# Decoder block: gated delta mixing, conformer convolution, Winograd feed-forward, RMS norm

A Trainium2 kernel in Tile, and a series of changes to it. Each change is traced through the code, then its result is given.

Python code emits one instruction stream per engine under `tc.manual_schedule(engines=ENGINES)`, while `Flow` models the engine clocks to decide when a generator task emits its next instructions. Weights arrive by DMA in `raw` and `uraw` tiles, and each 512-column piece is split into a rounded `hi` and a remainder `lo`, queued in `pieces`. The pieces are consumed by `mm3`, three matmuls per product that accumulate in PSUM banks. The up-projection forms seven Winograd products per tile of outputs from `XB` and `XT`, which `up_out` recombines. The gated result goes through the DRAM scratch `scr_a` and returns as split pairs `dhl` for the down-projection in two chunks, and Tile's slots and semaphores order every producer and consumer.

## The inputs

The reference program's inputs, by name, type and shape:

~~~text
x: float32 [1, 512, 2048]
mix_norm_g: float32 [1, 2048]
w_in: float32 [1, 2048, 5136]
conv_dw_w: float32 [1, 31, 1024]
conv_dw_b: float32 [1, 1024]
conv_ln_g: float32 [1, 1024]
conv_ln_b: float32 [1, 1024]
conv_pw_w: float32 [1, 1024, 1024]
conv_pw_b: float32 [1, 1024]
gdn_conv_w: float32 [1, 4, 2048]
gdn_a_log: float32 [1, 8]
gdn_dt_bias: float32 [1, 8]
gdn_norm_g: float32 [1, 128]
w_out: float32 [1, 2048, 2048]
ffn_norm_g: float32 [1, 2048]
w_up: float32 [1, 2048, 11264]
ffn_conv_w: float32 [1, 3, 5632]
ffn_conv_b: float32 [1, 5632]
w_down: float32 [1, 5632, 2048]
final_norm_g: float32 [2048]
~~~

## The kernel

This version passes the check below. Parts that the changes do not touch are left out, as marked.

~~~python
import heapq
from collections import Counter, deque
from contextlib import ExitStack
import numpy as np
import concourse.bacc as _bacc
import concourse.bass as bass
import concourse.tile as tile
from concourse import mybir
from concourse._compat import with_exitstack
from concourse.bass_utils import run_bass_kernel_spmd
F32 = mybir.dt.float32
BF16 = mybir.dt.bfloat16
F32R = mybir.dt.float32r
AF = mybir.ActivationFunctionType
ALU = mybir.AluOpType
AX = mybir.AxisListType
P = 128
T = 512
NB = 4
D = 2048
KT = D // P
CH = 1024
NC = CH // P
NH = 8
NG = 4
DFF = 5632
NF = DFF // P
CHUNKS = 2
FC = NF // CHUNKS
FP = -(-FC // 4)
EPS = 1e-6
TAPS = 31
ORDER = [
    ("a", 0), ("a", 1), ("q", 0), ("v", 0), ("v", 1), ("a", 2), ("q", 1), ("v", 2), ("v", 3), ("a", 3), ("a", 4),
    ("q", 2), ("v", 4), ("v", 5), ("z", 0), ("z", 1), ("a", 5), ("q", 3), ("v", 6), ("v", 7), ("z", 2), ("z", 3),
    ("a", 6), ("z", 4), ("z", 5), ("z", 6), ("z", 7), ("a", 7),
]
KH = KT // 2
PAIRS = [m for j in range(KH) for m in (j, j + KH)]
D_PRE, D_LEFT, D_RIGHT = 8, 38, 24
SPLIT_TILES = 1
BA_LAG = 3
WARM = 12
ENGINES = {getattr(mybir.EngineType, n) for n in ("PE", "DVE", "Activation", "Pool", "SP")}
COLS = [
    ("mix_g", KT), ("ffn_g", KT), ("fin_g", KT),
    ("dw_w", NC * TAPS), ("dw_b", NC), ("ln_g", NC), ("ln_b", NC), ("pw_b", NC),
    ("qkv_w", 16 * 4), ("norm_g", 1), ("fc_w", NF * 3), ("fc_b", NF),
    ("a_log", NH), ("dt_bias", NH),
]
OFF = {}
NP_ = 0
# ... lines 53 to 55 left out
CONSTS = [("ident", P), ("upper", P), ("strict", P), ("ones", P), ("m32", 64), ("sel", 16)]
COFF = {}
NCST = 0
# ... lines 59 to 62 left out
    def __init__(self):
        self.done = False
        self.waiters = []
class Engine:
    def __init__(self, flow, name, eng):
        self.flow = flow
        self.name = name
        self.eng = eng
    def __getattr__(self, op):
        f = getattr(self.eng, op)
        def call(*args, **kw):
            names = ("out", "in_") if op in ("copy", "dma_start", "tensor_copy") else ("out",)
            kw.update(zip(names, args))
            args = args[len(names) :]
            out = kw["out"]
            ins = [v for k, v in kw.items() if k != "out" and hasattr(v, "tensor")]
            ins += [v for v in args if hasattr(v, "tensor")]
            self.flow.account(self.name, op, out, ins, kw)
            if op in ("memset", "iota"):
                return f(out, *args)
            return f(**kw) if not args else f(out, *args, **{k: v for k, v in kw.items() if k != "out"})
        return call
class Flow:
    SEM = 0.14
    LEAD = 0.5
    MARGIN = 0.5
    EARLY = 0.0
    def __init__(self, nc):
        self.clock = {"pe": 0.0, "dve": 0.0, "act": 0.0, "pool": 0.0, "sp": 0.0, "hw": 0.0, "dma": 0.0}
        self.ready, self.last, self.avail, self.rings = {}, {}, {}, {}
        self.heap, self.seq = [], 0
# ... lines 94 to 100 left out
        self.vector = Engine(self, "dve", nc.vector)
        self.scalar = Engine(self, "act", nc.scalar)
        self.gpsimd = Engine(self, "pool", nc.gpsimd)
        self.sync = Engine(self, "sp", nc.sync)
    @property
    def now(self):
        return self.clock["pe"]
    def tile(self, pool, shape, dt, tag, bufs, name):
        t = pool.tile(list(shape), dt, tag=tag, bufs=bufs, name=name)
        ring = self.rings.setdefault((id(pool), tag), [])
        key = self.key(t)
        if len(ring) == bufs:
            old = min((n for n in ring if n in self.freed), key=lambda n: self.last.get(n, 0.0), default=ring[0])
            ring.remove(old)
            self.avail[key] = self.last.get(old, 0.0)
        ring.append(key)
        return t
    def key(self, ap):
        n = ap.tensor.name
        return n if not n.startswith(("scr_d", "scr_n", "scr_o", "scr_y", "scr_a", "scr_x", "x2")) else (n, ap.offset)
    def account(self, eng, op, out, ins, kw):
        c = self.clock
        ko, ki = self.key(out), [self.key(i) for i in ins]
        start = c[eng]
        for k in ki if op == "dma_start" else ki + [ko]:
            r, e = self.ready.get(k, (0.0, None))
            start = max(start, r + self.SEM * (not (e == eng == "pe")) + 0.05 * (e == "pe" != eng))
        start = max(start, self.avail.get(ko, 0.0) + self.SEM)
        if op == "dma_start":
            size = out.nbytes if hasattr(out, "nbytes") else 0
            size = int(np.prod(out.shape)) * 4
            if eng == "pool":
                c["pool"] = go = start + 1.08
            else:
                c[eng] = start
                c["hw"] = go = max(start, c["hw"]) + 0.45
            run = size / 360e3 * (2.0 if int(out.shape[-1]) * 4 < 512 else 1.0)
            c["dma"] = max(go + 0.65, c["dma"]) + run
            end = c["dma"] + 1.0
        else:
            n = int(np.prod(out.shape[1:]))
            ni = max([n] + [int(np.prod(i.shape[1:])) for i in ins]) if op in ("tensor_reduce", "bn_stats") else n
            if eng == "pe":
                rhs = kw.get("rhs", kw.get("identity"))
                cols = int(np.prod(rhs.shape[1:]))
                floor = 0.025
                if op == "transpose":
                    rate = 2
                elif rhs.dtype == F32:
                    rate, floor = 4, int(np.prod(kw["lhsT"].shape[1:])) / 600.0
                else:
                    rate, floor = 1, (cols + 32) / 2400.0
                dur = max(cols * rate / 2400.0, floor) + (0.0025 if rate > 1 else 0.0)
                if start - c["pe"] > 0.05:
                    self.stall += start - c["pe"]
                    self.log.append((round(c["pe"], 1), round(start - c["pe"], 2), str(ko)))
            elif eng == "act":
                ps = any(k.split("_")[0] in PSUM_NAMES for k in ki if isinstance(k, str))
                aps = sum(hasattr(kw.get(a), "tensor") for a in ("scale", "bias"))
                dur = n / 1200.0 + (0.051 if ps else 0.093) + 0.093 * aps
                f = kw.get("func")
                if f in (AF.Silu, AF.Exp, AF.Sigmoid) and f != self.table:
                    self.table = f
                    dur += 1.28
            elif eng == "dve":
                ap_scalar = op == "scalar_tensor_tensor" or hasattr(kw.get("scalar1"), "tensor")
                dur = (ni + (124 if ap_scalar else 66)) / 960.0
            else:
                dur = 0.96 if kw.get("op") == ALU.pow else n * (0.0009 if op == "memset" else 0.002) + 0.03
            end = c[eng] = start + dur
        self.ready[ko] = (end, eng if op != "dma_start" else None)
        for k in ki + [ko]:
            self.last[k] = max(self.last.get(k, 0.0), end)
    def spawn(self, gen, delay=0.0, event=None):
        ev = event or Event()
        self._push(self.now + delay, gen, ev)
        return ev
    def _push(self, t, gen, ev):
        heapq.heappush(self.heap, (t, self.seq, gen, ev))
        self.seq += 1
    def finish(self, ev):
        ev.done = True
        for w in ev.waiters:
            w[0] -= 1
            if w[0] == 0:
                self._push(self.now, w[1], w[2])
    def when(self, aps, early):
        t = 0.0
        for ap in aps:
            r, e = self.ready.get(self.key(ap), (0.0, None))
            t = max(t, r + self.SEM + 0.05 * (e == "pe"))
        return t - self.EARLY if early else t + self.MARGIN
    def run(self):
        while self.heap and self.heap[0][0] <= self.now:
            _, _, gen, ev = heapq.heappop(self.heap)
            while True:
# ... lines 197 to 226 left out
    def job(self, gen, front=False):
        (self.jobs.appendleft if front else self.jobs.append)([gen, 0.0])
    def tick(self):
        self.run()
        self.pump()
    def idle(self, cond):
        while not cond():
            t = self.now + 0.2
            if not self.jobs and self.heap:
                t = max(t, self.heap[0][0])
            elif not self.jobs:
                raise RuntimeError("nothing left to wait for")
            self.stall += t - self.now
            self.log.append((round(self.now, 1), round(t - self.now, 2), "idle"))
            self.clock["pe"] = t
            self.tick()
    def drain(self, events):
        self.idle(lambda: all(e.done for e in events))
    def settle(self, n):
        self.idle(lambda: len(self.jobs) <= n)
    def matmul(self, out, lhsT, rhs, start=True, stop=True):
        self.tensor.matmul(out=out, lhsT=lhsT, rhs=rhs, start=start, stop=stop)
    def transpose(self, out, in_, identity):
        self.tensor.transpose(out=out, in_=in_, identity=identity)
def N(*aps):
    return aps, False
def S(*aps):
    return aps, True
PSUM_NAMES = {
# ... lines 256 to 259 left out
def tile_trunk(ctx: ExitStack, tc: tile.TileContext, xT, w_k, w_ba, w_m, pw, w_out, w_up, w_down, par_d, cst_d, out):
    nc = tc.nc
    fl = Flow(nc)
    V, ACT, POOL, SP = fl.vector, fl.scalar, fl.gpsimd, fl.sync
    ctx.enter_context(tc.manual_schedule(engines=ENGINES))
    cpool = ctx.enter_context(tc.tile_pool(name="const", bufs=1))
    wpool = ctx.enter_context(tc.tile_pool(name="wts", bufs=1))
    actx, a2ctx, cctx, gctx = [ExitStack() for _ in range(4)]
    apools = [
        c.enter_context(tc.tile_pool(name=n, bufs=1, side="right", reuse_waits="tile"))
        for c, n in ((actx, "acts1"), (a2ctx, "acts2"))]
    bpool = cctx.enter_context(tc.tile_pool(name="conf", bufs=1, side="right"))
    gpool = gctx.enter_context(tc.tile_pool(name="gdn", bufs=1))
    acc_ps = ctx.enter_context(tc.tile_pool(name="acc_ps", bufs=1, space=bass.MemoryType.PSUM))
    misc_ps = ctx.enter_context(tc.tile_pool(name="misc_ps", bufs=1, space=bass.MemoryType.PSUM))
    dram = ctx.enter_context(tc.tile_pool(name="scratch", bufs=1, space=bass.MemoryType.DRAM))
    uid = [0]
    def nm(s):
        uid[0] += 1
        return f"{s}_{uid[0]}"
    def A(name, second=False):
        return fl.tile(apools[second], [P, T], F32R, "a", KT, nm(name))
    G_BUFS = {"kk": 8, "cv": 4, "qs": 2, "vb": 4, "qkd": 3, "qkm": 1, "o": 2, "oT": 1, "nL": 2, "s3": 3}
    C_BUFS = {"u": 5, "ca": 2, "cf": 3, "y": 1}
    def B(tag, name, dt=F32, shape=(P, T)):
        if tag in C_BUFS:
            return fl.tile(bpool, shape, dt, tag, C_BUFS[tag], nm(name))
        return fl.tile(gpool, shape, dt, tag, G_BUFS[tag], nm(name))
    def DE(name, shape):
        return fl.tile(gpool, shape, F32, "DE", 4, nm(name))
    def acc(name="acc"):
        fl.idle(lambda: fl.live["acc"] < 4)
        fl.live["acc"] += 1
        t = fl.tile(acc_ps, [P, T], F32, "acc", 4, nm(name))
        owner[t.tensor.name] = "acc"
        return t
    def misc(name="misc"):
        return fl.tile(misc_ps, [P, T], F32, "misc", 4, nm(name))
    def sm(name, cols, bufs=2, rows=P, pool=None):
        return fl.tile(pool or gpool, [rows, cols], F32, name, bufs, nm(name))
    owner = {}
    def alloc(tag, name, shape):
        fl.live[tag] += 1
        if tag == "misc":
            t = misc(name)
        elif tag == "acc":
            t = fl.tile(acc_ps, [P, T], F32, "acc", 4, nm(name))
        elif tag == "DE":
            t = DE(name, shape)
        elif tag == "s3":
            t = B(tag, name, shape=(P, 256))
        else:
            t = B(tag, name)
        owner[t.tensor.name] = tag
        return t
    def room(tag):
        return {"misc": 4, "acc": 4, "DE": 4, **G_BUFS, **C_BUFS}[tag] - fl.live[tag]
    queues = {}
    def turn(tag, n):
        q = queues.setdefault(tag, deque())
        me = object()
        q.append(me)
        while q[0] is not me or room(tag) < n:
            yield 0.2
        q.popleft()
    def G(tag, name, shape=None):
        yield from turn(tag, 1)
        return alloc(tag, name, shape)
    def G2(tag, *names):
        yield from turn(tag, len(names))
        return [alloc(tag, n, None) for n in names]
    def free(*tiles):
        for t in tiles:
            fl.live[owner.pop(t.tensor.name)] -= 1
            fl.freed.add(t.tensor.name)
    par = cpool.tile([P, NP_ - KT], F32, name="par")
    mix_g = cpool.tile([P, KT], F32, name="mix_g")
    cst = cpool.tile([P, NCST], F32, name="cst")
    ACT.dma_start(mix_g, par_d[:, 0:KT])
    def pc(n, i=0, w=1):
        return par[:, OFF[n] - KT + i : OFF[n] - KT + i + w]
    def cc(n, w):
        return cst[:, COFF[n] : COFF[n] + w]
# ... lines 343 to 348 left out
    mhalf = cpool.tile([P, 32], F32, name="mhalf")
# ... lines 350 to 352 left out
    wz = cpool.tile([P, T], BF16, name="wz")
# ... lines 354 to 357 left out
    def b4(ap):
        return ap.unsqueeze(1).to_broadcast([P, NB, P])
    def b4s(ap):
        return ap.unsqueeze(2).to_broadcast([P, NB, P])
    def v4(ap):
        return ap.rearrange("p (b c) -> p b c", b=NB)
    def blk(b):
        return slice(b * P, (b + 1) * P)
    def rsqrt_pow(src, cols, name, pool=None):
        r = sm(name, max(cols, NB), bufs=4, pool=pool)[:, 0:cols]
        POOL.tensor_tensor(out=r, in0=src, in1=mhalf[:, 0:cols], op=ALU.pow)
        return r
# ... lines 370 to 372 left out
    def load_next():
        i = len(raws)
        if i < (len(plan) if up_done else up_at + 3):
            src, n, step = plan[i]
            raw = fl.tile(wpool, [P, 1024], F32, "raw", 3, nm("wraw"))
            for o in range(0, n, n if i else step):
                e = o + (n if i else step)
                SP.dma_start(raw[:, o:e], src[:, o:e])
            raws.append(raw)
    def split_piece():
        i, o = nsplit
        if i >= len(plan):
            return
        if i == up_at + 2:
            have = len(pieces)
            for _ in up:
                if len(pieces) > have:
                    return
                yield
            nsplit[:] = [i + 1, 0]
            i, o = nsplit
        n, step = plan[i][1:]
        w = min(step, n - o)
        src = raws[i][:, o : o + w]
        if i >= len(plan) - 3 * SPLIT_TILES:
            hi, lo = DT("whi"), DT("wlo")
        else:
            hi = fl.tile(wpool, [P, 512], F32R, "hi", 4, nm("whi"))
            lo = fl.tile(wpool, [P, 512], F32R, "lo", 4, nm("wlo"))
        ACT.copy(out=hi[:, :w], in_=src)
        yield
        V.tensor_tensor(out=lo[:, :w], in0=src, in1=hi[:, :w].bitcast(F32), op=ALU.subtract)
        pieces.append((hi, lo))
        if o + w < n:
            nsplit[1] = o + w
        else:
            nsplit[:] = [i + 1, 0]
            load_next()
    def mm3(ps, whi, wlo, xhi, xlo, first, last):
        fl.matmul(ps, lhsT=whi, rhs=xhi, start=first, stop=False)
        fl.matmul(ps, lhsT=whi, rhs=xlo, start=False, stop=False)
        fl.matmul(ps, lhsT=wlo, rhs=xhi, start=False, stop=last)
        fl.tick()
    def mtile(xs, release=None):
        ps = acc()
        n = len(xs)
        k = 0
        while k < n:
            hi, lo = pieces.popleft()
            step = split_piece()
            for j in range(min(4, n - k, 8 - k % 8)):
                if xs[k] is None:
                    fl.idle(lambda: xs[k] is not None)
                sl = blk(j)
                mm3(ps, hi[:, sl], lo[:, sl], xs[k][0], xs[k][1], k == 0, k == n - 1)
                next(step, None)
                k += 1
                if release:
                    release(k - 1)
            for _ in step:
                pass
        return ps
# ... lines 435 to 453 left out
    def plan_tile(src, n):
        for o in range(0, n, 1024):
            plan.append((src[:, o : min(o + 1024, n)], min(1024, n - o), 512))
# ... lines 457 to 472 left out
    def split_scaled(src, g, name, alloc):
        hi = alloc(name + "h")
        lo = alloc(name + "l")
        ACT.activation(out=hi, in_=src, func=AF.Copy, scale=g)
        V.scalar_tensor_tensor(out=lo, in0=src, scalar=g, in1=hi.bitcast(F32), op0=ALU.mult, op1=ALU.subtract)
        return hi, lo
    def split_plain(src, name):
        hi = A(name + "h", True)
        lo = A(name + "l", True)
        ACT.copy(out=hi, in_=src)
        V.tensor_tensor(out=lo, in0=src, in1=hi.bitcast(F32), op=ALU.subtract)
        return hi, lo
    def add_square(src, total, alloc):
        if total is None:
            total = alloc("sqsum")
            ACT.activation(out=total, in_=src, func=AF.Square)
        else:
            sq = alloc("sq")
            ACT.activation(out=sq, in_=src, func=AF.Square)
            V.tensor_tensor(out=total, in0=total, in1=sq, op=ALU.add)
        return total
    def rms_rows(parts, blocks):
        yield N(*parts)
        ps = yield from G("misc", "stat")
        for b in blocks:
            for i, t in enumerate(parts):
                fl.matmul(
                    ps[:, b : b + 1], lhsT=t[:, blk(b)], rhs=ones[:, 0:1], start=i == 0, stop=i == len(parts) - 1)
        n, b0 = len(blocks), blocks[0]
        ms = sm("ms", NB, pool=cpool)
        V.tensor_scalar(out=ms[:, 0:n], in0=ps[:, b0 : b0 + n], scalar1=1.0 / D, scalar2=EPS, op0=ALU.mult, op1=ALU.add)
        free(ps)
        r = rsqrt_pow(ms[:, 0:n], n, "rstd", cpool)
        yield N(r)
        ps2 = yield from G("misc", "statb")
        for i in range(n):
            fl.matmul(ps2[:, blk(i)], lhsT=r[:, i : i + 1].to_broadcast([P, P]), rhs=ident)
        return r, ps2
    def rms_stats(total, bcast):
        r, ps2 = yield from rms_rows([total], range(NB))
        ACT.copy(out=bcast, in_=ps2)
        free(ps2)
        return r
    def rstd_tile(name):
        return fl.tile(cpool, [P, T], F32, "rstdb", 1, name)
    rstd_bc = rstd_tile("rstd1_bc")
    scr_n = dram.tile([NH * NB, P, P], F32, name="scr_n")
    scr_d = dram.tile([NH, P, T], F32, name="scr_d")
    scr_y = dram.tile([NC, P, T], F32, name="scr_y")
    scr_o = dram.tile([NH, P, T], F32, name="scr_o")
    scr_x = dram.tile([KT, P, T], F32, name="scr_x")
    scr_a = dram.tile([NF, P, T], F32, name="scr_a")
    scr_s, scr_t, scr_e = [dram.tile([NH * NB, P, 32], F32, name=n) for n in ("scr_s", "scr_t", "scr_e")]
    def nrows(h):
        return scr_n[h * NB : (h + 1) * NB].rearrange("b i j -> i b j")
    xg = []
    total = None
    k_ps = [acc() for _ in range(3)]
    ba_ps = alloc("misc", "ba", None)
    baw = B("cv", "baw")
    bah = [DE("bah", (P, 8, P)) for _ in range(2)]
    xtmp = lambda name: B("kk" if name == "x" else "vb", name)
    plan_all()
    up_at = len(plan) - 3 - CHUNKS * KT * 3
    xts = []
    def load_x():
        xs = B("kk", "x")
        SP.dma_start(xs, xT[len(xts)])
        xts.append(xs)
    def split_ba():
        POOL.memset(baw[:, KT * 16 :], 0.0)
        zpad = baw[:, KT * 16 : KT * 16 + 96].unsqueeze(1).to_broadcast([P, 8, 96])
        for i in range(2):
            src = baw[:, i * 128 : (i + 1) * 128].rearrange("p (k c) -> p k c", k=8)
            ACT.copy(out=bah[i][:, :, 0:16].bitcast(F32R), in_=src)
            V.tensor_tensor(out=bah[i][:, :, 16:32].bitcast(F32R), in0=src, in1=bah[i][:, :, 0:16], op=ALU.subtract)
            V.tensor_copy(bah[i][:, :, 32:P].bitcast(F32R), zpad)
    def ba_product(k):
        bw = bah[k // 8][:, k % 8, :].bitcast(F32R)
        fl.matmul(ba_ps, lhsT=bw, rhs=xg[k][0], start=k == 0, stop=False)
        fl.matmul(ba_ps, lhsT=bw, rhs=xg[k][1], start=False, stop=k == KT - 1)
# ... lines 554 to 590 left out
    gt = {n: gpool.tile([P, w], F32, name=n) for n, w in (
        ("beta", 32), ("nbeta", 32), ("graw", 32), ("ea", NH), ("eg", 96), ("nbeg", 32), ("baT", 64))}
    beta, nbeta, graw, ea, eg, nbeg = [gt[n] for n in ("beta", "nbeta", "graw", "ea", "eg", "nbeg")]
    graw_h, graw_l = [gpool.tile([P, 32], F32R, name=n) for n in ("graw_h", "graw_l")]
    upper_r = gpool.tile([P, P], F32R, name="upper_r")
# ... lines 596 to 680 left out
    def inv_norm(sq, mul, name):
        yield S(sq)
        a = sm("l2a", NB)
        V.tensor_reduce(out=a, in_=v4(sq), op=ALU.add, axis=AX.X)
        V.tensor_scalar(out=a, in0=a, scalar1=EPS, scalar2=mul, op0=ALU.add, op1=ALU.mult)
        return rsqrt_pow(a, NB, name)
    def transpose4(src):
        yield N(src)
        ps = yield from G("misc", "tr")
        for b in range(NB):
            fl.transpose(out=ps[:, blk(b)], in_=src[:, blk(b)], identity=ident)
        return ps
# ... lines 693 to 762 left out
    def dec_out(g, decs):
        for i in range(2):
            tp3 = yield from transpose4(decs[i])
            yield S(tp3)
            ACT.copy(out=decs[i], in_=tp3)
            SP.dma_start(scr_d[2 * g + i], decs[i])
            free(tp3, decs[i])
    def inversion(chains):
        POOL.memset(ti_, 0.0)
        POOL.memset(ti_.rearrange("p i j -> p (i j)")[:, 0 : 1024 : 33], 1.0)
        yield chains
        yield S(ls)
        fl.job(inversion_steps(), True)
# ... lines 776 to 787 left out
    def store_inverse():
        yield S(ti_)
        SP.dma_start(flat(scr_t), ti_.rearrange("p i j -> p (i j)"))
        ACT.copy(out=ls, in_=ti_.rearrange("p i j -> p j i"))
        SP.dma_start(flat(scr_e), ls.rearrange("p i j -> p (i j)"))
        fl.live["DE"] -= 2
# ... lines 794 to 889 left out
    def v_task(h, ps):
        vs = yield from conv_silu(ps, 8 + h, "v")
        tp = yield from transpose4(vs)
        free(vs)
        t = yield from G("vb", "vb")
        yield S(tp)
        V.tensor_tensor(out=v4(t), in0=v4(tp), in1=b4s(beta[:, h * NB : (h + 1) * NB]), op=ALU.mult)
        free(tp)
        vb[h] = t
# ... lines 899 to 1069 left out
    def in_done(k):
        if k < KH:
            fl.live["a"] -= 2
    def in_tile():
        left[0] -= 1
        return mtile(xg, None if left[0] else in_done)
# ... lines 1076 to 1105 left out
    opool = octx.enter_context(tc.tile_pool(name="mix", bufs=1, reuse_waits="tile"))
    yhl = [None] * NC
    def y_task(c):
        yield [ln_ev[c]]
        yield S(scr_y[c])
        y = B("cf", "yr")
        SP.dma_start(y, scr_y[c])
        yield S(y)
        yhl[c] = split_plain(y, "y")
    y_ev = [fl.spawn(y_task(c)) for c in range(NC)]
    for m in PAIRS:
        t = fl.tile(opool, [P, T], F32, "xo", 4, nm("xo"))
        SP.dma_start(t, xT[m])
        ps = mtile(obhl)
        V.tensor_tensor(out=t, in0=t, in1=ps, op=ALU.add)
        free(ps)
        SP.dma_start(scr_x[m], t)
    fl.drain(y_ev)
    ahl = []
    for m in range(NC):
        ps = mtile(yhl)
        hi, lo = A("ah"), A("al")
        ACT.activation(out=hi, in_=ps, func=AF.Identity, bias=pc("pw_b", m))
        V.scalar_tensor_tensor(
            out=lo, in0=ps, scalar=pc("pw_b", m), in1=hi.bitcast(F32), op0=ALU.add, op1=ALU.subtract)
        free(ps)
        ahl.append((hi, lo))
# ... lines 1133 to 1135 left out
    xpool = xctx.enter_context(tc.tile_pool(name="operands", bufs=1, reuse_waits="tile"))
    tpool = tctx.enter_context(tc.tile_pool(name="halves", bufs=1, side="right", reuse_waits="tile"))
    XT = [fl.tile(xpool, [P, 4, T], F32R, "xt", KH, nm("xt")) for _ in range(KH)]
    XB = [fl.tile(xpool, [P, 3, T], F32R, "xb", KH, nm("xb")) for _ in range(KH)]
    HT = T // 2
    def v2(ap):
        return ap.rearrange("p (a b) -> p a b", b=HT)
    def operands(j, xa, xb):
        h = fl.tile(tpool, [P, 2 * T], F32, "h", 2, nm("h"))
        for i, x in enumerate((xa, xb)):
            ACT.activation(out=h[:, i * T : (i + 1) * T], in_=x, func=AF.Copy, scale=pc("ffn_g", j + i * KH))
        fl.live["xv"] -= 2
        yield S(h)
        d = fl.tile(tpool, [P, 2 * T], F32, "d", 2, nm("d"))
        b, xt = XB[j], XT[j]
        ACT.copy(out=b[:, 0, 0:HT], in_=h[:, 0:HT])
        ACT.copy(out=b[:, 1:3, 0:HT], in_=v2(h[:, T:]))
        V.tensor_tensor(
            out=v2(d[:, 0:T]), in0=h.rearrange("p (a b) -> p a b", b=T)[:, :, HT:T], in1=v2(h[:, 0:T]),
            op=ALU.subtract)
        yield S(b)
        V.tensor_tensor(out=b[:, 0, HT:T], in0=h[:, 0:HT], in1=b[:, 0, 0:HT].bitcast(F32), op=ALU.subtract)
        V.tensor_tensor(out=d[:, T : T + HT], in0=h[:, T + HT :], in1=d[:, 0:HT], op=ALU.subtract)
        V.tensor_tensor(out=b[:, 1:3, HT:T], in0=v2(h[:, T:]), in1=b[:, 1:3, 0:HT].bitcast(F32), op=ALU.subtract)
        V.tensor_tensor(out=d[:, T + HT :], in0=h[:, T : T + HT], in1=d[:, T : T + HT], op=ALU.subtract)
        yield S(d)
        ACT.copy(out=xt[:, :, 0:HT], in_=v2(d))
        yield S(xt)
        V.tensor_tensor(out=xt[:, :, HT:T], in0=v2(d), in1=xt[:, :, 0:HT].bitcast(F32), op=ALU.subtract)
    xvs = []
    def load_xv():
        if len(xvs) < KT:
            fl.idle(lambda: fl.live["xv"] < 6)
            fl.live["xv"] += 1
            xvs.append(fl.tile(tpool, [P, T], F32, "xv", 6, nm("xv")))
            SP.dma_start(xvs[-1], scr_x[PAIRS[len(xvs) - 1]])
    def S2(name):
        pool, bufs = (xpool, 1) if name == "sqsum" else (tpool, 2)
        return fl.tile(pool, [P, T], F32, name, bufs, nm(name))
    load_xv()
    total = None
    op_ev = []
    for i, m in enumerate(PAIRS):
        load_xv()
        ps = mtile(ahl)
        t = xvs[i]
        V.tensor_tensor(out=t, in0=t, in1=ps, op=ALU.add)
        free(ps)
        SP.dma_start(scr_x[m], t)
        total = add_square(t, total, S2)
        if i % 2:
            op_ev.append(fl.spawn(operands(i // 2, xvs[i - 1], t)))
    rstd2 = rstd_tile("rstd2_bc")
    fl.drain(op_ev)
    fl.spawn(rms_stats(total, rstd2))
    tctx.close()
    actx.close()
    dpre = ctx.enter_context(tc.tile_pool(name="down0", bufs=1, side="right", reuse_waits="tile"))
    upool = uctx.enter_context(tc.tile_pool(name="up", bufs=1, side="right", reuse_waits="tile"))
    dpools = [(dpre, D_PRE)]
    def U(tag, bufs, w=T, dt=F32):
        return fl.tile(upool, [P, w], dt, tag, bufs, nm(tag))
    def up_products():
        blocks = {}
        def load(f, *names):
            for n in names:
                if f == NF:
                    if n in (11, 22):
                        up_done.append(True)
                        load_next()
                    continue
                i, j = n // 10 - 1, n % 10 - 1
                if n in (11, 22):
                    t = fl.tile(wpool, [P, 1024], F32, "raw", 3, nm("wraw"))
                else:
                    t = U("uraw", 3, 1024)
                SP.dma_start(t, w_up[2 * f + i][:, j * 1024 : (j + 1) * 1024])
                blocks[f, n] = t
        pend = deque()
        def cast(t, o):
            if o:
                hi, lo = U("uhi", 4, 512, F32R), U("ulo", 4, 512, F32R)
            else:
                hi, lo = [fl.tile(wpool, [P, 512], F32R, n, 4, nm("w" + n)) for n in ("hi", "lo")]
            src = t[:, o * 512 : o * 512 + 512]
            ACT.copy(out=hi, in_=src)
            pend.append((src, hi, lo))
        def low():
            src, hi, lo = pend.popleft()
            V.tensor_tensor(out=lo, in0=src, in1=hi.bitcast(F32), op=ALU.subtract)
            pieces.append((hi, lo))
        def combine(out, a, b, op=ALU.subtract):
            V.tensor_tensor(out=out, in0=a, in1=b, op=op)
        blocks.update({(0, n): raws[up_at + i] for i, n in enumerate((11, 22, 12))})
        load(0, 21)
        def steps(f, a11, a22, a12, a21):
            def start():
                load(f + 1, 21)
                if f:
                    load(f + 1, 11)
            def s2():
                combine(a22, a22, a11)
                load(f + 1, 22 if f else 11)
            return [
                (a11, start, None), (a22, None, lambda: combine(a22, a21, a22, ALU.add)),
                (a12, lambda: combine(a21, a11, a21), None), (a22, None, s2),
                (a21, lambda: combine(a12, a12, a22), lambda: load(f + 1, 12)),
                (a22, None, None if f else lambda: load(1, 22)), (a12, None, None)]
        then = None
        for f in range(NF):
            units = steps(f, *[blocks.pop((f, n)) for n in (11, 22, 12, 21)])
            if f == 0:
                units[0][1]()
                units[1][2]()
                yield
                units = units[2:]
            for t, *acts in units:
                for o in (0, 1):
                    cast(t, o)
                    yield
                    if len(pend) > 1:
                        low()
                    if then:
                        then()
                        yield
                    then = acts[o]
        low()
        load_next()
    up = up_products()
    def refill(depth):
        while len(pieces) < depth:
            yield from split_piece()
    def bank(tag, name):
        fl.idle(lambda: room(tag) > 0)
        return alloc(tag, name, None)
    def up_out(f, s1, bx, by, bz, bv, ev2, ev3, ev4):
        yield [ev2]
        yield S(bv)
        g = U("g", 2, 2 * T)
        V.tensor_tensor(out=g[:, 0:HT], in0=s1, in1=bv[:, 0:HT], op=ALU.add)
        free(bv)
        yield [ev3]
        yield S(bx)
        s2 = U("s2", 2, HT)
        V.tensor_tensor(out=s2, in0=s1, in1=bx[:, HT:T], op=ALU.add)
        free(bx)
        yield S(s2)
        u = U("u34", 2)
        V.tensor_tensor(out=v2(u), in0=s2.unsqueeze(1).to_broadcast([P, 2, HT]), in1=v2(by), op=ALU.add)
        V.tensor_tensor(out=g[:, T + HT :], in0=u[:, HT:T], in1=by[:, 0:HT], op=ALU.add)
        free(by)
        yield [ev4]
        yield S(bz)
        V.tensor_tensor(out=g[:, HT : T + HT], in0=u, in1=bz, op=ALU.add)
        free(bz)
        raw = U("fg", 2)
        V.tensor_tensor(out=raw, in0=g[:, 0:T], in1=rstd2, op=ALU.mult)
        yield S(raw)
        a = U("fa", 2)
        ACT.activation(out=a, in_=raw, func=AF.Identity, scale=pc("fc_w", f * 3 + 2), bias=pc("fc_b", f))
        yield S(a)
        for s in (1, 2):
            V.scalar_tensor_tensor(
                out=a[:, s:], in0=raw[:, : T - s], scalar=pc("fc_w", f * 3 + 2 - s), in1=a[:, s:],
                op0=ALU.mult, op1=ALU.add)
        yield S(a)
        ACT.activation(out=a, in_=a, func=AF.Silu)
        yield S(a)
        V.tensor_tensor(out=a, in0=a, in1=g[:, T:], op=ALU.mult)
        yield S(a)
        SP.dma_start(scr_a[f], a)
    dhl = [None] * NF
    def DT(name):
        for pool, n in dpools:
            if fl.live[id(pool)] < n:
                fl.live[id(pool)] += 1
                t = fl.tile(pool, [P, T], F32R, "d", n, nm(name))
                owner[t.tensor.name] = id(pool)
                return t
    def d_room():
        return sum(n - fl.live[id(pool)] for pool, n in dpools)
    def act_split(f, hi, lo):
        yield S(lo)
        ACT.copy(out=hi, in_=lo.bitcast(F32))
        yield S(hi)
        V.tensor_tensor(out=lo, in0=lo.bitcast(F32), in1=hi.bitcast(F32), op=ALU.subtract)
        dhl[f] = (hi, lo)
    def act_loads(fs):
        for f in fs:
            while d_room() < 2:
                yield 0.2
            yield [out_ev[f]]
            yield S(scr_a[f])
            hi, lo = DT("dh"), DT("dl")
            SP.dma_start(lo.bitcast(F32), scr_a[f])
            fl.spawn(act_split(f, hi, lo))
    out_ev = []
    for f in range(NF):
        bx, by = bank("acc", "bx"), bank("acc", "by")
        bz, bv = bank("misc", "bz"), bank("misc", "bv")
        ev2, ev3, ev4 = Event(), Event(), Event()
        if f == NF - 1:
            early = fl.spawn(act_loads(range(D_PRE // 2)))
        for n, (b, c, x) in enumerate((
                (bx, 0, [t[:, 0] for t in XB]), (bz, HT, [t[:, 3] for t in XT]), (bv, 0, [t[:, 1] for t in XB]),
                (by, 0, [t[:, 0] for t in XT]), (by, HT, [t[:, 1] for t in XT]), (bx, HT, [t[:, 2] for t in XT]),
                (bz, 0, [t[:, 2] for t in XB]))):
            for k in range(KH):
                if k % 4 == 0:
                    hi, lo = pieces.popleft()
                    step = refill(3 if f == NF - 1 and n > 3 else 6)
                sl = blk(k % 4)
                mm3(
                    b[:, c : c + HT], hi[:, sl], lo[:, sl], x[k][:, 0:HT], x[k][:, HT:T],
                    k == 0, k == KH - 1)
                next(step, None)
                if k % 4 == 3:
                    for _ in step:
                        pass
            if n == 0:
                s1 = U("s1", 2, HT)
                ACT.copy(out=s1, in_=bx[:, 0:HT])
                out_ev.append(fl.spawn(up_out(f, s1, bx, by, bz, bv, ev2, ev3, ev4)))
            elif n == 2:
                fl.finish(ev2)
            elif n == 5:
                fl.finish(ev3)
            elif n == 6:
                fl.finish(ev4)
    fl.drain([early])
    xctx.close()
    dleft = ctx.enter_context(tc.tile_pool(name="down1", bufs=1, reuse_waits="tile"))
    x2g = [dleft.tile([P, 4, T], F32, tag="x2", bufs=KT // 4, name=nm("x2")) for _ in range(KT // 4)]
    x2 = [x2g[m // 4][:, m % 4, :] for m in range(KT)]
    dpools.append((dleft, D_LEFT))
    def second_half():
        yield [*out_ev]
        uctx.close()
        dpools.append((ctx.enter_context(tc.tile_pool(name="down2", bufs=1, side="right", reuse_waits="tile")), D_RIGHT))
        lpool.append(dpools[-1][0])
    lpool = []
    def L(name):
        return fl.tile(lpool[0], [P, T], F32, "lt", 4, nm(name))
    def d_free(f):
        free(*dhl[f])
    fl.spawn(second_half())
    fl.spawn(act_loads(range(D_PRE // 2, NF)))
    class View:
        def __init__(self, c):
            self.c = c
        def __len__(self):
            return FC
        def __getitem__(self, k):
            return dhl[self.c * FC + k]
    def load_x2(m):
        if m < KT:
            SP.dma_start(x2[m], scr_x[m])
    def down_add(m, ps, ts):
        t = L("dt")
        V.tensor_tensor(out=t[:, ts], in0=ps, in1=rstd2[:, ts], op=ALU.mult)
        V.tensor_tensor(out=x2[m][:, ts], in0=x2[m][:, ts], in1=t[:, ts], op=ALU.add)
    def down(c, m):
        ps = mtile(View(c), (lambda k: d_free(c * FC + k)) if m == KT - 1 else None)
        fl.idle(lambda: bool(lpool))
        down_add(m, ps, slice(0, T))
        free(ps)
    load_x2(0)
    load_x2(1)
    for m in range(KT):
        load_x2(m + 2)
        down(0, m)
    total = None
    for m in range(KT - SPLIT_TILES):
        down(1, m)
        total = add_square(x2[m], total, L)
        ACT.activation(out=x2[m], in_=x2[m], func=AF.Copy, scale=pc("fin_g", m))
    last = View(1)
    def finish(half, sq):
        ts = slice(half * 256, (half + 1) * 256)
        _, ps2 = yield from rms_rows([total, sq], (2 * half, 2 * half + 1))
        for g, a, b in [(0, 0, 2), (0, 2, 4)] + [(g, 0, 4) for g in range(1, KT // 4)]:
            for m in range(4 * g + a, 4 * g + b):
                while fl.clock["dve"] > fl.now + 0.3:
                    yield 0.1
                V.tensor_tensor(out=x2[m][:, ts], in0=x2[m][:, ts], in1=ps2[:, 0:256], op=ALU.mult)
            SP.dma_start(
                out[4 * g + a : 4 * g + b].rearrange("m p t -> p m t")[:, :, ts], x2g[g][:, a:b, ts])
        free(ps2)
    kept, done = [], []
    for half in range(2):
        ts = slice(half * 256, (half + 1) * 256)
        for i, ps in enumerate(half_tiles(last, SPLIT_TILES, kept, half)):
            m = KT - SPLIT_TILES + i
            down_add(m, ps[:, 0:256], ts)
            free(ps)
            sq = L("sqh")
            ACT.activation(out=sq[:, ts], in_=x2[m][:, ts], func=AF.Square)
            ACT.activation(out=x2[m][:, ts], in_=x2[m][:, ts], func=AF.Copy, scale=pc("fin_g", m))
            if i < SPLIT_TILES - 1:
                V.tensor_tensor(out=total[:, ts], in0=total[:, ts], in1=sq[:, ts], op=ALU.add)
        done.append(fl.spawn(finish(half, sq)))
    fl.drain(done)
    return fl
def _tiles(w, kt):
    k, n = w.shape
    return np.ascontiguousarray(w.reshape(kt, P, n // P, P).transpose(2, 1, 0, 3).reshape(n // P, P, kt * P))
def _constants():
    c = np.zeros((P, NCST), np.float32)
    i = np.arange(P)
    c[:, COFF["ident"] : COFF["ident"] + P] = np.eye(P)
    c[:, COFF["upper"] : COFF["upper"] + P] = i[:, None] <= i[None, :]
    c[:, COFF["strict"] : COFF["strict"] + P] = i[:, None] > i[None, :]
    c[:, COFF["ones"] : COFF["ones"] + P] = 1.0
    n = np.concatenate([np.arange(32, 64), np.arange(96, 128)])
    c[:, COFF["m32"] : COFF["m32"] + 64] = (i[:, None] // 64 == n[None, :] // 64) & (i[:, None] % 64 < 32)
    c[0:32, COFF["sel"] : COFF["sel"] + 16] = np.concatenate([np.eye(16), np.eye(16)])
    return c
def kernel(**inputs):
    a = {k: np.asarray(v) for k, v in inputs.items()}
    def cols(v, n):
        return v.reshape(n, P).T
    xT = np.ascontiguousarray(a["x"][0].T).reshape(KT, P, T)
# ... lines 1458 to 1476 left out
    def put(n, v):
        par[:, OFF[n] : OFF[n] + v.shape[1]] = v
# ... lines 1479 to 1490 left out
    put("a_log", np.tile(a["gdn_a_log"], (P, 1)))
    put("dt_bias", np.tile(a["gdn_dt_bias"], (P, 1)))
# ... lines 1493 to 1498 left out
    aps = [nc.dram_tensor(k, v.shape, mybir.dt.from_np(v.dtype), kind="ExternalInput").ap() for k, v in arrays.items()]
    o = nc.dram_tensor("out_0_dram", (KT, P, T), F32, kind="ExternalOutput").ap()
    with tile.TileContext(nc) as tc:
        global FLOW
        FLOW = tile_trunk(tc, *aps, o)
# ... lines 1504 to 1509 left out
~~~

## The check

Each version is built for the chip and then run in the instruction-level simulator with its race detector on. The run must end, and the outputs must be finite and agree with the reference within bounds. A version can fail by a data race (a PSUM bank conflict among them), a semaphore race, a deadlock, NaN or inf, wrong values, a read of memory that it has not written, or a refusal by the build. The simulator fills memory that was never written with NaN and refuses most reads of bytes that still belong to an earlier tile. Tile gives a tile its slot at its first write; tiles of one tag take their slots in the order in which the code first writes them, while other ready work may be reordered; a deadlock over slots is found when the kernel is built.

## Change 1, to the kernel above

~~~diff
--- before.py
+++ after.py
@@ -1151,13 +1151,16 @@
         ACT.copy(out=b[:, 0, 0:HT], in_=h[:, 0:HT])
         ACT.copy(out=b[:, 1:3, 0:HT], in_=v2(h[:, T:]))
         V.tensor_tensor(
-            out=v2(d[:, 0:T]), in0=h.rearrange("p (a b) -> p a b", b=T)[:, :, HT:T], in1=v2(h[:, 0:T]),
+            out=v2(d[:, 0:T]), in0=v2(h)[:, 0::3, :], in1=h[:, HT:T].unsqueeze(1).to_broadcast([P, 2, HT]),
             op=ALU.subtract)
         yield S(b)
         V.tensor_tensor(out=b[:, 0, HT:T], in0=h[:, 0:HT], in1=b[:, 0, 0:HT].bitcast(F32), op=ALU.subtract)
-        V.tensor_tensor(out=d[:, T : T + HT], in0=h[:, T + HT :], in1=d[:, 0:HT], op=ALU.subtract)
+        V.scalar_tensor_tensor(
+            out=d[:, T : T + HT], in0=h[:, T + HT :], scalar=-1.0, in1=d[:, 0:HT], op0=ALU.mult, op1=ALU.subtract)
         V.tensor_tensor(out=b[:, 1:3, HT:T], in0=v2(h[:, T:]), in1=b[:, 1:3, 0:HT].bitcast(F32), op=ALU.subtract)
-        V.tensor_tensor(out=d[:, T + HT :], in0=h[:, T : T + HT], in1=d[:, T : T + HT], op=ALU.subtract)
+        V.scalar_tensor_tensor(
+            out=d[:, T + HT :], in0=h[:, T : T + HT], scalar=-1.0, in1=d[:, T : T + HT], op0=ALU.mult,
+            op1=ALU.subtract)
         yield S(d)
         ACT.copy(out=xt[:, :, 0:HT], in_=v2(d))
         yield S(xt)
~~~

The change rewrites how `operands` forms the four quarters of `d`: the first subtraction takes its inputs from other slices of `h`, and two later ones become `scalar_tensor_tensor` with a scalar of -1.0. Two things are to be checked: whether each quarter copied into `xt` has the sign that `up_products` and `up_out` assume, and whether the strided `in0` and the broadcast `in1` pair the intended halves of `h`.

Call the four 256-column quarters of `h` A1, A2 (from `xa`) and B1, B2 (from `xb`). The kernel above puts A2 − A1, B2 − A2, B2 − A2 + A1 and B1 − B2 + A2 − A1 into `d`. The new lines give A1 − A2 and B2 − A2. With the scalar −1.0 the third is −B2 − (A1 − A2), and the fourth is −B1 minus the third. Quarters 0, 2 and 3 are therefore negated and quarter 1 is not, while `b` still holds A1, B1 and B2.

`up_products` and `up_out` are untouched. `s2` adds `bx[:, HT:T]`, the product with quarter 2, to `s1`; that term now enters with the wrong sign. Every quarter of `g` except `g[:, 0:HT]` is built on `s2`.

`v2(h)[:, 0::3, :]` selects quarters 0 and 3, and the broadcast supplies A2 to both. The halves are the intended ones, but minuend and subtrahend are exchanged in the first pair only. Early tokens are hit too: `a` is multiplied by `g[:, T:]`, whose first half is wrong, so the outputs are finite and false.

Verdict: it gives wrong values.

Result: the version gave wrong values.

~~~text
output 0 (1, 512, 2048): relative error 1.485e+00 (under 2e-2 is asked for); farthest at (0, 68, 65): -34.50483322143555 for 34.41547775268555
~~~

## Change 2, to the kernel above

~~~diff
--- before.py
+++ after.py
@@ -1,6 +1,7 @@
 import heapq
 from collections import Counter, deque
 from contextlib import ExitStack
+from itertools import chain
 import numpy as np
 import concourse.bacc as _bacc
 import concourse.bass as bass
@@ -1262,9 +1263,6 @@
         low()
         load_next()
     up = up_products()
-    def refill(depth):
-        while len(pieces) < depth:
-            yield from split_piece()
     def bank(tag, name):
         fl.idle(lambda: room(tag) > 0)
         return alloc(tag, name, None)
@@ -1343,7 +1341,8 @@
             for k in range(KH):
                 if k % 4 == 0:
                     hi, lo = pieces.popleft()
-                    step = refill(3 if f == NF - 1 and n > 3 else 6)
+                    steps = 1 + (2 * n + k // 4 < 3) * ((f == 0) - (f == NF - 1))
+                    step = chain(*[split_piece() for _ in range(steps)])
                 sl = blk(k % 4)
                 mm3(
                     b[:, c : c + HT], hi[:, sl], lo[:, sl], x[k][:, 0:HT], x[k][:, HT:T],
~~~

The change removes `refill` and has the up-projection loop chain a computed number of `split_piece` calls, where before it filled `pieces` to a depth. Two things are to be checked: whether every `split_piece` call adds exactly one pair to `pieces`, also where `up` hands over to the plan, and whether the pairs held at once fit the slots of `hi`, `lo`, `uhi` and `ulo`.

Inside `up`, one `low()` normally separates two yields, so a call returns after one pair. At the end no yield stands between the `low()` after the last cast and the closing `low()`. That call gets two pairs, leaves the `for`, and splits a plan piece as well: three pairs. `refill` absorbed the excess by testing the depth. The new count makes 616 calls for 616 pops and takes 3 pairs as the depth at the start, the depth to which `refill` returned at the end; its 3 → 6 → 3 becomes 3 → 6 → 5.

After the handover every pair, up to the last three plan entries, uses `hi`, with 4 slots. The loop ends with d0 to d4 queued, d4 taking d0's slot once d0's matmuls finish. `mtile` pops d0, and after its first `mm3` emits the `ACT.copy` of d5, with d1 to d4 holding all 4 slots.

d1 is released by matmuls on `dhl[4]` to `dhl[7]`. Their `act_loads` was spawned just before, and `act_split` waits out a load, so its `ACT.copy` stands behind d5's on the manually ordered ACT queue. ACT waits for d1, and d1 for ACT. `load_next` also wants the `raw` slot that d5 has yet to read.

Verdict: it deadlocks.

Result: the version deadlocked.

~~~text
DeadlockException: Deadlock detected!
Tile whi_3380_18687 (needed by I-18689, InstTensorCopy from kernel.py::84) is waiting for a slot of tag 'hi' of pool 'wts' (bufs=4); all of that tag's slots are held by whi_3324_18542, whi_3327_18560, whi_3330_18578, whi_3334_18599.
Tile wraw_3382_18694 (needed by I-18695, InstDMACopy from kernel.py::84) is waiting for a slot of tag 'raw' of pool 'wts' (bufs=3); all of that tag's slots are held by wraw_3321_18524, wraw_3326_18549, wraw_3333_18588.
If the tiles on a line above must be live at the same time, raise bufs= for their tag or give some of them another tag.
  line 1500, in kernel: with tile.TileContext(nc) as tc:
~~~

## Change 3, to the kernel above

This one passes the check and is taken as given; later changes start from it.

~~~diff
--- before.py
+++ after.py
@@ -122,7 +122,7 @@
         c = self.clock
         ko, ki = self.key(out), [self.key(i) for i in ins]
         start = c[eng]
-        for k in ki if op == "dma_start" else ki + [ko]:
+        for k in ki if op == "dma_start" and "accum_op" not in kw else ki + [ko]:
             r, e = self.ready.get(k, (0.0, None))
             start = max(start, r + self.SEM * (not (e == eng == "pe")) + 0.05 * (e == "pe" != eng))
         start = max(start, self.avail.get(ko, 0.0) + self.SEM)
@@ -508,9 +508,9 @@
         for i in range(n):
             fl.matmul(ps2[:, blk(i)], lhsT=r[:, i : i + 1].to_broadcast([P, P]), rhs=ident)
         return r, ps2
-    def rms_stats(total, bcast):
+    def rms_stats(total, bcast, sign=1.0):
         r, ps2 = yield from rms_rows([total], range(NB))
-        ACT.copy(out=bcast, in_=ps2)
+        ACT.activation(out=bcast, in_=ps2, func=AF.Copy, scale=sign)
         free(ps2)
         return r
     def rstd_tile(name):
~~~

## Change 4, on top of change 3

~~~diff
--- before.py
+++ after.py
@@ -37,6 +37,7 @@
 ]
 KH = KT // 2
 PAIRS = [m for j in range(KH) for m in (j, j + KH)]
+PRODUCTS = [["11", "22", "s1", "12", "s2", "s3", "s4"], ["s1", "11", "22", "s2", "12", "s3", "s4"]]
 D_PRE, D_LEFT, D_RIGHT = 8, 38, 24
 SPLIT_TILES = 1
 BA_LAG = 3
@@ -1143,7 +1144,7 @@
     def operands(j, xa, xb):
         h = fl.tile(tpool, [P, 2 * T], F32, "h", 2, nm("h"))
         for i, x in enumerate((xa, xb)):
-            ACT.activation(out=h[:, i * T : (i + 1) * T], in_=x, func=AF.Copy, scale=pc("ffn_g", j + i * KH))
+            ACT.activation(out=h[:, i * T : (i + 1) * T], in_=x, func=AF.Copy, scale=neg_g[:, j + i * KH : j + i * KH + 1])
         fl.live["xv"] -= 2
         yield S(h)
         d = fl.tile(tpool, [P, 2 * T], F32, "d", 2, nm("d"))
@@ -1151,17 +1152,22 @@
         ACT.copy(out=b[:, 0, 0:HT], in_=h[:, 0:HT])
         ACT.copy(out=b[:, 1:3, 0:HT], in_=v2(h[:, T:]))
         V.tensor_tensor(
-            out=v2(d[:, 0:T]), in0=h.rearrange("p (a b) -> p a b", b=T)[:, :, HT:T], in1=v2(h[:, 0:T]),
+            out=v2(d[:, 0:T]), in0=v2(h)[:, 0::3, :], in1=h[:, HT:T].unsqueeze(1).to_broadcast([P, 2, HT]),
             op=ALU.subtract)
         yield S(b)
         V.tensor_tensor(out=b[:, 0, HT:T], in0=h[:, 0:HT], in1=b[:, 0, 0:HT].bitcast(F32), op=ALU.subtract)
-        V.tensor_tensor(out=d[:, T : T + HT], in0=h[:, T + HT :], in1=d[:, 0:HT], op=ALU.subtract)
+        V.scalar_tensor_tensor(
+            out=d[:, T : T + HT], in0=h[:, T + HT :], scalar=-1.0, in1=d[:, 0:HT], op0=ALU.mult, op1=ALU.subtract)
         V.tensor_tensor(out=b[:, 1:3, HT:T], in0=v2(h[:, T:]), in1=b[:, 1:3, 0:HT].bitcast(F32), op=ALU.subtract)
-        V.tensor_tensor(out=d[:, T + HT :], in0=h[:, T : T + HT], in1=d[:, T : T + HT], op=ALU.subtract)
+        V.scalar_tensor_tensor(
+            out=d[:, T + HT :], in0=h[:, T : T + HT], scalar=-1.0, in1=d[:, T : T + HT], op0=ALU.mult,
+            op1=ALU.subtract)
         yield S(d)
         ACT.copy(out=xt[:, :, 0:HT], in_=v2(d))
         yield S(xt)
         V.tensor_tensor(out=xt[:, :, HT:T], in0=v2(d), in1=xt[:, :, 0:HT].bitcast(F32), op=ALU.subtract)
+    neg_g = cpool.tile([P, KT], F32, name="neg_g")
+    V.tensor_scalar(out=neg_g, in0=pc("ffn_g", 0, KT), scalar1=-1.0, scalar2=0.0, op0=ALU.mult, op1=ALU.add)
     xvs = []
     def load_xv():
         if len(xvs) < KT:
@@ -1187,7 +1193,7 @@
             op_ev.append(fl.spawn(operands(i // 2, xvs[i - 1], t)))
     rstd2 = rstd_tile("rstd2_bc")
     fl.drain(op_ev)
-    fl.spawn(rms_stats(total, rstd2))
+    fl.spawn(rms_stats(total, rstd2, -1.0))
     tctx.close()
     actx.close()
     dpre = ctx.enter_context(tc.tile_pool(name="down0", bufs=1, side="right", reuse_waits="tile"))
@@ -1196,21 +1202,24 @@
     def U(tag, bufs, w=T, dt=F32):
         return fl.tile(upool, [P, w], dt, tag, bufs, nm(tag))
     def up_products():
+        def block(f, n):
+            i, j = n // 10 - 1, n % 10 - 1
+            return w_up[2 * f + i][:, j * 1024 : (j + 1) * 1024]
         blocks = {}
-        def load(f, *names):
-            for n in names:
-                if f == NF:
-                    if n in (11, 22):
-                        up_done.append(True)
-                        load_next()
-                    continue
-                i, j = n // 10 - 1, n % 10 - 1
-                if n in (11, 22):
-                    t = fl.tile(wpool, [P, 1024], F32, "raw", 3, nm("wraw"))
-                else:
-                    t = U("uraw", 3, 1024)
-                SP.dma_start(t, w_up[2 * f + i][:, j * 1024 : (j + 1) * 1024])
-                blocks[f, n] = t
+        def load(f, n):
+            if f < NF:
+                blocks[f, n] = t = fl.tile(wpool, [P, 1024], F32, "raw", 3, nm("wraw"))
+                SP.dma_start(t, block(f, n))
+            elif n != 12:
+                up_done.append(True)
+                load_next()
+        def add(t, f, n):
+            POOL.dma_start(t, block(f, n), accum_op=ALU.add)
+        def pair(f, tag, bufs, n):
+            if f < NF:
+                blocks[f, tag] = t = U(tag, bufs, 1024)
+                SP.dma_start(t, block(f, n))
+                add(t, f, 21)
         pend = deque()
         def cast(t, o):
             if o:
@@ -1336,10 +1345,13 @@
         ev2, ev3, ev4 = Event(), Event(), Event()
         if f == NF - 1:
             early = fl.spawn(act_loads(range(D_PRE // 2)))
-        for n, (b, c, x) in enumerate((
-                (bx, 0, [t[:, 0] for t in XB]), (bz, HT, [t[:, 3] for t in XT]), (bv, 0, [t[:, 1] for t in XB]),
-                (by, 0, [t[:, 0] for t in XT]), (by, HT, [t[:, 1] for t in XT]), (bx, HT, [t[:, 2] for t in XT]),
-                (bz, 0, [t[:, 2] for t in XB]))):
+        products = {
+            "s1": (by, 0, [t[:, 0] for t in XT]), "11": (bx, 0, [t[:, 0] for t in XB]),
+            "22": (bz, HT, [t[:, 3] for t in XT]), "s2": (bx, HT, [t[:, 2] for t in XT]),
+            "12": (bv, 0, [t[:, 1] for t in XB]), "s3": (by, HT, [t[:, 1] for t in XT]),
+            "s4": (bz, 0, [t[:, 2] for t in XB])}
+        for n, w in enumerate(PRODUCTS[f > 0]):
+            b, c, x = products[w]
             for k in range(KH):
                 if k % 4 == 0:
                     hi, lo = pieces.popleft()
@@ -1352,15 +1364,15 @@
                 if k % 4 == 3:
                     for _ in step:
                         pass
-            if n == 0:
+            if w == "11":
                 s1 = U("s1", 2, HT)
                 ACT.copy(out=s1, in_=bx[:, 0:HT])
                 out_ev.append(fl.spawn(up_out(f, s1, bx, by, bz, bv, ev2, ev3, ev4)))
-            elif n == 2:
+            elif w == "12":
                 fl.finish(ev2)
-            elif n == 5:
+            elif w == "s3":
                 fl.finish(ev3)
-            elif n == 6:
+            elif w == "s4":
                 fl.finish(ev4)
     fl.drain([early])
     xctx.close()
@@ -1393,7 +1405,7 @@
     def down_add(m, ps, ts):
         t = L("dt")
         V.tensor_tensor(out=t[:, ts], in0=ps, in1=rstd2[:, ts], op=ALU.mult)
-        V.tensor_tensor(out=x2[m][:, ts], in0=x2[m][:, ts], in1=t[:, ts], op=ALU.add)
+        V.tensor_tensor(out=x2[m][:, ts], in0=x2[m][:, ts], in1=t[:, ts], op=ALU.subtract)
     def down(c, m):
         ps = mtile(View(c), (lambda k: d_free(c * FC + k)) if m == KT - 1 else None)
         fl.idle(lambda: bool(lpool))
~~~

The change negates the operands and `rstd2`, reorders the up-projection products by `PRODUCTS`, loads every block under `raw`, and defines accumulating-DMA helpers. Two things are to be checked: whether `up_products` puts pairs into `pieces` in the order, and with the signs, that `PRODUCTS`, `up_out` and `down_add` expect, and whether the three slots of `raw` hold all blocks that `load` keeps live.

`PRODUCTS[0]` pops in the order 11, 22, s1, 12, and `PRODUCTS[1]` begins with s1. `steps` still emits `a11`, `a22`, `a12`, then the sum in `a22`, and its `combine` calls keep their old operations, although the operands now carry other signs. Pairs and products thus disagree from the third product on. That fault would show only in values, after a build.

The slots are met earlier. `blocks.update` takes `raws[up_at + i]` as blocks 11, 22 and 12 of `f` 0, which fill the three slots of `raw`. The next line, `load(0, 21)`, now allocates a fourth `raw` tile, and its DMA is that tile's first write, so one of the three must be released.

`a11` is last read in `s2` by `combine(a22, a22, a11)`. Its `a22` is the result of `combine(a22, a21, a22, ALU.add)`, which needs block 21. `a22` is cast again after `s2`, and `a12` is cast after `combine(a12, a12, a22)`, so both also wait on block 21. All 3 slots are held by tiles whose release needs the waiting load: the circle is closed.

Verdict: it deadlocks.

Result: the version deadlocked.

~~~text
DeadlockException: Deadlock detected!
Tile wraw_1481_7204 (needed by I-7205, InstDMACopy from kernel.py::84) is waiting for a slot of tag 'raw' of pool 'wts' (bufs=3); all of that tag's slots are held by wraw_1441_6985, wraw_1450_7035, wraw_1459_7082.
If the tiles on a line above must be live at the same time, raise bufs= for their tag or give some of them another tag.
  line 1513, in kernel: with tile.TileContext(nc) as tc:
~~~
